# A change to a kernel

A Trainium2 kernel in raw Bass. Each change is traced through the code before it is run; then its result is given, and at the end why.

## The inputs

From the reference program:

~~~python
D_MODEL = 1024
BATCH = 1
SEQ = 128
DEPTH = 4
DEC_BATCH = 1
DEC_SEQ = 128
PAST_LEN = 128
GRID_W = 64
N_MIXERS = 4
N_HYENA = (DEPTH + 3) // 4
N_GLA = (DEPTH + 2) // 4
N_FNET = (DEPTH + 1) // 4
N_POOL = DEPTH // 4
HY_ORDER = 2
HY_BANDS = 8
HY_EMB = 1 + 2 * HY_BANDS
HY_FILTER_HIDDEN = 64
HY_FAST_DECAY = 0.3
HY_SLOW_DECAY = 1.5
HY_DECAY_TARGET = 1e-2
GLA_HEADS = 4
GLA_DK = D_MODEL // 2 // GLA_HEADS
GLA_DV = D_MODEL // GLA_HEADS
GLA_GATE_RANK = 16
GLA_GATE_NORMALIZER = 16.0
GLA_CHUNK = 64
FNET_GROUPS = 4
POOL_WINDOWS = (2, 4, 8, 16)
POOL_GROUP = D_MODEL // len(POOL_WINDOWS)
MOE_GROUPS = 4
MOE_PER_GROUP = 4
MOE_EXPERTS = MOE_GROUPS * MOE_PER_GROUP
MOE_HIDDEN = D_MODEL // 2
NORM_EPS = 1e-6
kernel_name = 'hybrid_diffusion_trunk_step'
~~~

The reference program's inputs, by name, type and shape:

~~~text
x_prompt: float32 [1, 128, 1024]
x_sample: float32 [1, 128, 1024]
state_gla: float32 [1, 1, 2, 4, 128, 256]
c: float32 [1, 1024]
c_ctx: float32 [1024]
w_ada: float32 [4, 1024, 6144]
b_ada: float32 [4, 6144]
norm_g: float32 [4, 2, 1024]
hy_w_in: float32 [1, 1024, 3072]
hy_b_in: float32 [1, 3072]
hy_conv_w: float32 [1, 3, 3072]
hy_conv_b: float32 [1, 3072]
hy_f_w1: float32 [1, 17, 64]
hy_f_b1: float32 [1, 64]
hy_f_freq: float32 [1, 64]
hy_f_w2: float32 [1, 64, 64]
hy_f_b2: float32 [1, 64]
hy_f_w3: float32 [1, 64, 4096]
hy_skip: float32 [1, 2, 1024]
hy_w_out: float32 [1, 1024, 1024]
hy_b_out: float32 [1, 1024]
gla_w_q: float32 [1, 1024, 512]
gla_w_k: float32 [1, 1024, 512]
gla_w_v: float32 [1, 1024, 1024]
gla_w_g: float32 [1, 1024, 1024]
gla_w_gk1: float32 [1, 2, 1024, 16]
gla_w_gk2: float32 [1, 2, 16, 512]
gla_b_gk: float32 [1, 2, 512]
gla_norm_g: float32 [1, 256]
gla_w_o: float32 [1, 1024, 1024]
fn_w_out: float32 [1, 1024, 1024]
fn_b_out: float32 [1, 1024]
pool_w: float32 [1, 4, 256, 256]
pool_b: float32 [1, 1024]
pool_scale: float32 [1, 1024]
moe_w_rg: float32 [4, 1024, 4]
moe_w_re: float32 [4, 1024, 16]
moe_w1: float32 [4, 16, 1024, 512]
moe_w3: float32 [4, 16, 1024, 512]
moe_w2: float32 [4, 16, 512, 1024]
final_g: float32 [1024]
~~~

## The kernel

This version passes the check below. Parts that the changes do not touch are left out, as marked.

~~~python
import math
from contextlib import ExitStack
import numpy as np
import concourse.bass as bass
from concourse import mybir
F32 = mybir.dt.float32
BF16 = mybir.dt.bfloat16
F32R = mybir.dt.float32r
I32 = mybir.dt.int32
U8 = mybir.dt.uint8
ALU = mybir.AluOpType
ACT = mybir.ActivationFunctionType
AX = mybir.AxisListType
D = 1024
L = 128
G = 2
NT = G * L
P = 128
KD = D // P
LAYERS = 4
# ... lines 21 to 26 left out
EXPERTS, EGROUPS, FF = 16, 4, 512
SLOTS = 64
# ... lines 29 to 45 left out
def constants():
    n = np.arange(L)
    f = np.arange(P)
# ... lines 49 to 61 left out
    dft = np.concatenate([fwd_re, fwd_im, k_im, k_d, inv_re, inv_im], axis=1)
    bands = np.linspace(1e-4, HY_BANDS - 1, HY_BANDS)
    a = (2 * np.pi * n / L)[:, None] * bands[None]
    pos = np.concatenate([(n / L)[:, None], np.cos(a), -np.sin(a)], axis=-1).T
    deltas = np.linspace(math.log(1e-2) / 1.5, math.log(1e-2) / 0.3, D)
    window = np.exp(-np.linspace(0, 1, L)[:, None] * np.abs(deltas)[None])
    c = D // 4
    ch = 2 * np.pi * np.outer(np.arange(c), np.arange(c)) / c
    cs = np.concatenate([np.cos(ch), np.sin(ch)], axis=1).reshape(2, P, 2 * c).transpose(1, 0, 2).reshape(P, -1)
    tok = 2 * np.pi * np.outer(n, n) / L
    fnet = np.concatenate([cs, np.cos(tok) / math.sqrt(L * c), -np.sin(tok) / math.sqrt(L * c)], axis=1)
    def mean(length, k):
        m = np.zeros((length, length))
        for t in range(length):
            lo, hi = max(t - k // 2, 0), min(t + k - k // 2, length)
            m[t, lo:hi] = 1.0 / (hi - lo)
        return m
    pool = []
    for g in range(G):
        for k in WINDOWS:
# ... lines 82 to 88 stand in the diff
    mask = np.concatenate([same & (s <= t % CH), same & (s >= t % CH)], axis=1)
    masks = np.concatenate([np.triu(np.ones((P, P)), 1), mask], axis=1)
    out = {"base": base, "masks": masks, "dft": dft, "pos": pos, "window": window, "fnet": fnet, "pool": pool}
    return {k: v.astype(np.float32) for k, v in out.items()}
def piece_stream():
    def ada(n, lo=0, hi=KD):
        return [("ada", n, k) for k in range(lo, hi)]
    def pieces(name, count):
        return [(name, c) for c in range(count)]
    before = [ada(0) + pieces("w_in", 12) + ada(1) + ada(2) + ada(3) + pieces("w_out", 4) + ada(4),
              ada(5, 0, 5) + pieces("wq", 2) + ada(5, 5) + pieces("wk", 2) + pieces("wv", 4) + pieces("wg", 4)
              + ada(6) + pieces("wo", 4) + ada(7),
              ada(8) + pieces("fn", 4) + ada(9),
              ada(10, 0, 5) + pieces("pool", 1) + ada(10, 5) + ada(11)]
# ... lines 103 to 118 left out
def build(nc, a):
    stream = piece_stream()
    where, fills = {}, [0] * RING
    for what, slot, _ in stream:
        if slot is None:
# ... lines 124 to 130 left out
    def s(name):
        if name not in sems:
            sems[name] = ctx.enter_context(nc.semaphore(name))
        return sems[name]
    def sb(name, shape, dt=F32):
        return ctx.enter_context(nc.sbuf_tensor(name, shape, dt))
    with ctx:
# ... lines 138 to 140 left out
        hT = sb("hT", [P, KD, G, L])
# ... lines 142 to 144 left out
        base = sb("base", [P, 216])
        ident, iota, tie, stack = base[:, 0:128], base[:, 128:192], base[:, 192:196], base[:, 196:216]
# ... lines 147 to 151 left out
        scale = sb("scale", [P, LAYERS, 2, KD, G])
# ... lines 153 to 160 left out
        bank = [ctx.enter_context(nc.psum_tensor(f"bank{i}", [P, 512], F32)) for i in range(8)]
        def ar(lo, *dims):
            n = int(np.prod(dims))
            v = arena[:, lo:lo + n]
            if len(dims) == 1:
                return v
            names = "abcd"[:len(dims)]
            return v.rearrange(f"p ({' '.join(names)}) -> p {' '.join(names)}",
                               **dict(zip(names, dims)))
# ... lines 170 to 180 left out
        skip_row = ar(10240, HY_ORDER, D)
        k_even, k_odd = ar(15360, HY_ORDER, D), ar(12288, HY_ORDER, D)
        win = ar(14336, D)
        spec = ar(0, 3, HY_ORDER, D)
        uT = ar(6144, 24, G, L)
        zt = ar(12288, G, D)
        prod = ar(14336, D)
        ysp = ar(15360, 2, D)
        up = ar(17408, 4, G, L + 2)
        hflat = hT[:].rearrange("p k g t -> p (k g t)")
        prods = [[prod, ar(18432, D)], [hflat[:, 0:D], hflat[:, D:2 * D]]]
        upper, mask32 = ar(19472, P), ar(19600, 2, P)
        fsmall = ar(18448, 8, P)
# ... lines 194 to 200 stand in the diff
        yv = [exact("yv_big", 5632, D), exact("yv_rest", 4096, D)]
        sel = exact("sel", 6656, G, 2, 2, SLOTS)
        selw = ar(7168, 2, G, 2, SLOTS)
        lraw, rt = ar(7168, NT), ar(7424, 240)
        comb = ar(7680, G, EXPERTS)
        memb = ar(7712, EXPERTS).bitcast(BF16).rearrange("p (g n) -> p g n", g=G)
        rank = ar(7744, G, EXPERTS)
        lg = ar(7776, G, 20)
        wcol = ar(7816, 1)
        selT = exact("selT", 7824, NT)
# ... lines 211 to 217 left out
        vrow = ar(2048, G, D)
# ... lines 219 to 246 left out
        r_wt, r_mt, r_rk = rtv(128, G, 4), rtv(136, G, 4), rtv(144, G, EXPERTS)
        r_mx, r_rd = rtv(176, 1), rtv(177, 4)
        route_exp = [(r_ge, r_gd), (r_de, r_dd)]
# ... lines 250 to 252 left out
        def freed(what):
            k = what[0]
            if k == "ada":
# ... lines 256 to 266 left out
        def source(what):
            k, c = what[:2]
            if k == "ada":
# ... lines 270 to 284 left out
        def needed_rounds(eng, i):
            eng.wait_ge(s("rounds_known"), i + 1)
            return eng.value_load(over[0:1, 0:1], min_val=1, max_val=NT // SLOTS)
# ... lines 288 to 309 left out
        def _(sp):
# ... lines 311 to 366 left out
            sp.dma_start(a["y"][:, 0:4], hT[:, 0:4]).then_inc(s("stored"), 16)
# ... lines 368 to 383 left out
        mm = nc.tensor.matmul
        tr = nc.tensor.transpose
        def pe_gla(pe, arrived, ada, ada_turned, norm, h_ready, project, residual):
# ... lines 387 to 479 left out
            for h in range(HEADS):
                pe.wait_ge(s("osq_ready"), h + 1)
                dst = bank[4 + h // 2][:, (h % 2) * NT:(h % 2) * NT + NT]
# ... lines 483 to 487 left out
            residual(1, "wo", oT, lambda k: pe.wait_ge(s("o_ready"), k + 1), turned=6, beside=7)
# ... lines 489 to 497 left out
        def _(pe):
# ... lines 499 to 504 left out
            def ada(n, lo, hi):
                if lo == 0 and n:
                    pe.wait_ge(s("mod_ready"), {2: 1, 3: 2}.get(n, n))
                for k in range(lo, hi):
                    w = arrived(("ada", n, k), 4)
                    for j in range(4):
                        last = mm(ada_bank(n)[32 * j:32 * j + 32, :], condT[:, G * k:G * k + 32], w[:, j, :],
                                  start=k == 0, stop=k == KD - 1)
                    last.then_inc(s("ada_mm"), 1)
# ... lines 514 to 524 left out
            def norm(n, beside=None):
                if n % 2:
                    pe.wait_ge(s("squares_added"), (KD - 2) * (n // 2 + 1))
                for k in (0, KD - 1) if n % 2 else range(KD):
                    sum_squares(n, k)
                    if beside is not None:
                        ada(beside, 0 if k == 0 else 1, 1 if k == 0 else 4)
# ... lines 532 to 534 left out
            def project(dst, name, m, done, rhs=None, ready=None):
                w = arrived((name, m // 2), KD)
                for k in range(KD):
                    if ready:
                        ready(k)
                    last = mm(dst, w[:, k, (m % 2) * P:(m % 2) * P + P],
                              (hT[:, k] if rhs is None else rhs[:, k]).rearrange("p g t -> p (g t)"),
                              start=k == 0, stop=k == KD - 1)
                last.then_inc(s(done), 1)
            def residual(i, name, rhs, ready=None, turned=None, beside=None):
                for m in range(KD):
# ... lines 546 to 548 left out
                    if m == 0 and turned is not None:
                        ada_turned(turned)
                norm(2 * i + 1, beside)
            def gather(pre, t, b):
                for k in (2 * t, 2 * t + 1):
                    for n in range(2 * G):
                        last = mm(bank[b][:, (k % 2) * NT:(k % 2) * NT + NT], htok[n % 2][:, n // 2, k * P:k * P + P],
# ... lines 556 to 562 left out
            def scatter(pre, n, quarters=(0, 1), first_pair=False, last_pair=False):
                if 0 in quarters:
                    pe.wait_ge(s(pre + "selT_ready"), primed(n + 1))
                for h in quarters:
                    pe.wait_ge(s(pre + "yv_rest"), primed(2 * n + 1 + h))
                    for m in range(4 * h, 4 * h + 4):
                        for part in yv:
                            last = mm(half(m), part[:, m * P:m * P + P], selT[:],
                                      start=first_pair and m % 2 == 0 and part is yv[0], stop=False,
                                      skip_group_check=True)
# ... lines 573 to 576 left out
            def experts_in(pre, n, kind, x, j, weights, ready):
                for q in range(SLABS):
                    w = weights(kind, q).rearrange("p k (e n) -> p k e n", e=2)
                    ready(q)
                    for kk in range(2):
                        k = 2 * q + kk
                        for e in range(2):
                            at = P * e + SLOTS * j
                            last = mm(bank[4 + kind][SLOTS * e:SLOTS * e + SLOTS, :], x[:, k, at:at + SLOTS],
                                      w[:, kk, e, :], start=k == 0, stop=k == KD - 1)
                    last.then_inc(s(pre + USED[kind]), 1)
            def hidden_rows(pre, n):
                pe.wait_ge(s(pre + "hid_ready"), primed(n + 1))
                for f in range(4):
                    last = tr(bank[4][:, f * P:f * P + P], sil[:, f * P:f * P + P], ident)
                last.then_inc(s(pre + "hidT_mm"), 1)
            def slot_weights(pre, n, j):
                for g in range(G):
                    last = tr(bank[5][:, g * P:g * P + P], selw[:, j, g].rearrange("p e n -> p (e n)"), ident)
                last.then_inc(s(pre + "selT_mm"), 1)
            def experts_out(pre, n, weights, ready):
                pe.wait_ge(s(pre + "hidT_ready"), primed(n + 1))
                for q in range(SLABS):
# ... lines 600 to 602 left out
                    for ff in range(2):
                        f = 2 * (q % 2) + ff
                        for e in range(2):
                            last = mm(bank[6 + q // 2][SLOTS * e:SLOTS * e + SLOTS, :],
                                      hidT[:, f, SLOTS * e:SLOTS * e + SLOTS], w[:, ff, e, :], start=f == 0, stop=f == 3)
                    last.then_inc(s(pre + "y_mm"), 1)
            def clear_sums():
                for m in range(4):
                    mm(bank[m][:], zeros[:], zeros[:, 0:1].broadcast_to([P, 512]), start=True, stop=False,
                       skip_group_check=True)
            def moe_round(i, turned):
                pe.wait_ge(s("sel_ready"), COUPLES * i + 1)
                first_gather("", 4 * COUPLES * i)
                if turned is not None:
                    ada_turned(turned)
                for p in range(PAIRS):
# ... lines 619 to 639 left out
                    if more:
# ... lines 641 to 644 left out
                        if p == 0 and turned is not None:
# ... lines 646 to 684 left out
            def moe(i, beside=None):
                pe.wait_ge(s("rw_loaded"), 16 * (i + 1))
                for k in range(KD):
                    h_ready(2 * i + 1, k)
                    j = 32 * (k % 4)
                    last = mm(bank[4][j:j + 32, 0:NT], rw[:, k, :], hT[:, k].rearrange("p g t -> p (g t)"),
                              start=k < 4, stop=k >= 4)
                last.then_inc(s("logits_mm"), 1)
                for g in range(G):
                    for k in range(KD):
                        last = tr(bank[2 * g + k // 4][:, (k % 4) * P:(k % 4) * P + P], hT[:, k, g], ident)
                    if g == 0:
                        last.then_inc(s("htok_tr"), 1)
                        pe.wait_ge(s("logits"), i + 1)
                        for gg in range(G):
                            lt = mm(bank[5][:, gg * 32:gg * 32 + 20], lraw[:, gg * P:gg * P + P], stack)
# ... lines 701 to 707 stand in the diff
                mm(bank[4][:, 16:32], upper16[:], mb[1], start=True, stop=False)
# ... lines 709 to 714 stand in the diff
            def one_round(b, i):
                pe.wait_ge(s("x_added"), KD * (2 * i + 2))
                pe.wait_ge(s("fb_rounds_added"), primed(b // COUPLES))
                further_round(b, i)
            FRE, FIM, KIM, KD_, IRE, IIM = [cm[:, n * P:n * P + P] for n in range(6)]
            def spectrum(first, end):
                for c in range(first, end):
# ... lines 722 to 725 left out
                    mm(bank[c % 4][:], (FRE, KIM, KD_)[w], (k_odd if w == 1 else k_even)[:, o, h * 512:h * 512 + 512]) \
                        .then_inc(s("spec_mm"), 1)
            pe.wait_ge(s("filter_loaded"), 16)
            mm(bank[5][0:HY_HID, 0:L], fsmall[0:HY_EMB, 1, 0:HY_HID], fsmall[0:HY_EMB, 0, :]).then_inc(s("f_mm"), 1)
            pe.wait_ge(s("f_sin"), 1)
            for h in range(2):
                last = mm(bank[5][HY_HID * h:HY_HID * h + HY_HID, 0:L], fsmall[0:HY_HID, 2, 0:HY_HID],
# ... lines 733 to 736 left out
            for c in range(4):
                if c == 3:
                    pe.wait_ge(s("k_ready"), 2)
                for n in range(2):
                    mm(bank[(4, 0, 2, 4)[c] + n][:], fsmall[:, 5 + 2 * n, :], w3f[:, c * 512:c * 512 + 512]) \
# ... lines 742 to 744 left out
            ada(0, 0, 2)
# ... lines 746 to 748 left out
            ada(0, 2, 4)
            spectrum(4, 8)
            ada(0, 4, 6)
            spectrum(8, 12)
            ada(0, 6, 8)
            pe.wait_ge(s("base_loaded"), 16)
# ... lines 755 to 762 left out
            def to_rows(n):
# ... lines 764 to 769 left out
                for k in range(KD):
                    last = tr(bank[4 + k // 4][:, (k % 4) * P:(k % 4) * P + P], uT[:, k, n % G], ident)
                last.then_inc(s("zt_tr"), 1)
            def forward(n):
# ... lines 774 to 776 left out
                for w, f in enumerate((FRE, FIM)):
                    for h in range(2):
                        last = mm(bank[2 * w + h][:], f, zt[:, n % G, h * 512:h * 512 + 512])
                last.then_inc(s("zf_mm"), 1)
            def inverse(n):
# ... lines 782 to 785 left out
                for k in range(KD):
                    dst = bank[4 + k // 4][:, (k % 4) * P:(k % 4) * P + P]
                    mm(dst, ysp[:, 0, k * P:k * P + P], IRE, start=True, stop=False)
                    last = mm(dst, ysp[:, 1, k * P:k * P + P], IIM, start=False, stop=True)
                last.then_inc(s("zi_mm"), 1)
            to_rows(0)
            ada(1, 0, 1)
            forward(0)
            to_rows(1)
            ada(1, 1, 5)
            forward(1)
            inverse(0)
            ada(1, 5, 8)
            ada(2, 0, 3)
            to_rows(2)
            ada_turned(1)
            ada(2, 3, 4)
            forward(2)
            inverse(1)
            ada(2, 4, 8)
            ada(3, 0, 2)
            to_rows(3)
            ada_turned(2)
            ada(3, 2, 3)
            forward(3)
            inverse(2)
            ada(3, 3, 8)
# ... lines 813 to 815 left out
            residual(0, "w_out", rhs=uT, beside=4)
            moe(0, 4)
            pe_gla(pe, arrived, ada, ada_turned, norm, h_ready, project, residual)
            moe(1, 7)
            ada(8, 0, 2)
            norm(4)
            ada(8, 2, 5)
            pe.wait_ge(s("cm_loaded"), 16 * 2)
            cg, cl, sl = cm[:, 0:1024].rearrange("p (k n) -> p k n", k=2), cm[:, 1024:1152], cm[:, 1152:1280]
            for g in range(G):
                for r in range(4):
# ... lines 827 to 829 left out
                    for k in range(2):
                        if g == 0:
                            h_ready(4, 2 * r + k)
                        last = mm(bank[n % 4][:], hT[:, 2 * r + k, g], cg[:, k, :], start=k == 0, stop=k == 1)
                    last.then_inc(s("mix_mm"), 1)
            ada(8, 5, 8)
            pe.wait_ge(s("mix_rows"), 8)
            for m in range(KD):
                for g in range(G):
                    dst = half(m)[:, g * L:g * L + L]
                    rws = fnp[:, g, m // 2]
                    mm(dst, rws[:, (m % 2) * P:(m % 2) * P + P], cl, start=True, stop=False)
                    last = mm(dst, rws[:, 256 + (m % 2) * P:256 + (m % 2) * P + P], sl, start=False, stop=True)
# ... lines 843 to 846 left out
            residual(2, "fn", rhs=fnm, beside=9)
            moe(2, 9)
            ada(10, 0, 2)
            norm(6)
            ada(10, 2, 5)
            pw = arrived(("pool", 0), KD)
            pe.wait_ge(s("cm_loaded"), 16 * 3)
            for g in range(G):
                for r in range(4):
                    n = 4 * g + r
                    dst = bank[n // 2][:, (n % 2) * 256:(n % 2) * 256 + 256]
                    for k in range(2):
                        if g == 0:
                            h_ready(6, 2 * r + k)
                        last = mm(dst, hT[:, 2 * r + k, g], pw[:, 2 * r + k, :], start=k == 0, stop=k == 1)
                    if r % 2:
                        last.then_inc(s("mix_mm"), 1)
            ada(10, 5, 8)
            pe.wait_ge(s("mix_rows"), 12 + 4)
            for m in range(KD):
                for g in range(G):
                    last = mm(half(m)[:, g * L:g * L + L], plr[:, g, m // 2, (m % 2) * P:(m % 2) * P + P],
# ... lines 869 to 872 left out
            ada(11, 0, 8)
# ... lines 874 to 879 left out
        def _(act):
            reg = fb_count(act, "act_extra_couples")
            prime(act, "yv_big")
            act_fn = nc.scalar.activation
            chained = [0]
            def chain(ins):
                chained[0] += 1
                ins.then_inc(s("act_chain"), 1)
                act.wait_ge(s("act_chain"), chained[0])
            act.dma_start(base[:], a["c_base"]).then_inc(s("base_loaded"), 16)
# ... lines 890 to 892 left out
            def square(n, k):
# ... lines 894 to 897 left out
                act_fn(hT[:, k], xT[:, k], ACT.Square).then_inc(s("squares"), 1)
            def load_log_exp():
                nc.scalar.preload_act_table_set("natural_log_exp_and_others")
            def inverse_root(n):
                act.wait_ge(s("square_sum"), n + 1)
                chain(act_fn(rstd[:].rearrange("p g t -> p (g t)"), bank[6][:, 0:NT], ACT.Ln, bias=eps, scale=1.0 / D))
                act_fn(rstd[:], rstd[:], ACT.Exp, scale=-0.5).then_inc(s("rstd_ready"), 1)
# ... lines 905 to 909 left out
            def shift(n):
                i, w = n // 2, n % 2
                for k in range(KD):
                    act.wait_ge(s("normed"), KD * n + k + 1)
                    act_fn(hT[:, k, 0], hT[:, k, 0], ACT.Identity, bias=mod[:, i, 24 * w + k, 0:1],
                           scale=scale[:, i, w, k, 0:1]).then_inc(s("h0_ready"), 1)
            def residual(i, bias, src):
                for m in range(KD):
                    act.wait_ge(s("res_mm"), KD * i + m + 1 if i < 3 else KD * i + (m | 1) + 1)
                    if m >= 4:
                        act.wait_ge(s("x_added"), KD * 2 * i + m - 3)
                    ins = dict(bias=vcol(bias, m)) if bias else {}
# ... lines 922 to 927 stand in the diff
                act.wait_ge(s(pre + "gathered"), n)
                act_fn(dst[:, 2 * t:2 * t + 2], bank[b][:].rearrange("p (k n) -> p k n", k=2), ACT.Copy) \
                    .then_inc(s(pre + "xg_ready"), 1)
            def first_evac(pre, cc, dst):
                for t, b in enumerate((4, 6, 5, 6)):
                    evac(pre, b, t, dst, 4 * cc + t + 1)
            def gate(pre, n):
                act.wait_ge(s(pre + "h1_mm"), primed(SLABS * (n + 1)))
                act.wait_ge(s(pre + "hidT_mm"), primed(n))
                act_fn(sil[:], bank[4][:], ACT.Silu).then_inc(s(pre + "sil_ready"), 1)
            def weighted(pre, n):
                act.wait_ge(s(pre + "selT_ready"), primed(n + 1))
                act.wait_ge(s(pre + "scattered"), primed(n))
                for h in range(2):
                    act.wait_ge(s(pre + "y_mm"), primed(n * SLABS + 2 * h + 2))
                    act_fn(yv[0][:, 512 * h:512 * h + 512], bank[6 + h][:], ACT.Identity, scale=wcol) \
# ... lines 944 to 957 left out
                        gate("fb_", 2 * (b + c) + j)
                        weighted("fb_", 2 * (b + c) + j)
            def moe(i):
                inverse_root(2 * i + 1)
                shift(2 * i + 1)
                act.wait_ge(s("logits_mm"), i + 1)
                act_fn(lraw, bank[4][:, 0:NT], ACT.Copy).then_inc(s("logits"), 1)
# ... lines 965 to 975 stand in the diff
                act.wait_ge(s("x_added"), KD * (2 * i + 2))
                act.wait_ge(s("fb_rounds_added"), primed(b // COUPLES))
                further_round(b)
                act.wait_ge(s("fb_rounds_added"), primed(b // COUPLES + 1))
            act.wait_ge(s("vec_loaded"), 16)
            act.wait_ge(s("cond_ready"), 1)
            for g, name in enumerate(("c_ctx", "c")):
                act_fn(condT[:, 0:KD * G].rearrange("p (k g) -> p k g", g=G)[:, :, g], vcol(name, 0, KD), ACT.Silu) \
                    .then_inc(s("cond_ready"), 1)
            for n, parts in enumerate((HY_HID, P)):
                act.wait_ge(s("f_arg"), n + 1)
                act_fn(fsmall[0:parts, 4 + n, :], fsmall[0:parts, 3, :], ACT.Sin).then_inc(s("f_sin"), 1)
            def spectrum(c):
                act.wait_ge(s("spec_mm"), c + 1)
                act_fn(spec[:, c // 4, (c // 2) % 2, (c % 2) * 512:(c % 2) * 512 + 512], bank[c % 4][:], ACT.Copy) \
# ... lines 991 to 996 left out
            for m in range(24):
# ... lines 998 to 1000 left out
                act_fn(up[:, m % 4, :, 1:L + 1], bank[m % 4][:, 0:NT].rearrange("p (g t) -> p g t", g=G), ACT.Identity,
                       bias=vcol("hy_b_in", m)).then_inc(s("up_ready"), 1)
            for n in range(4):
                act.wait_ge(s("zt_tr"), n + 1)
                for h in range(2):
                    act_fn(zt[:, n % 2, h * 512:h * 512 + 512], bank[4 + h][:], ACT.Copy).then_inc(s("zt_ready"), 1)
# ... lines 1007 to 1010 left out
            for b in range(2):
                act.wait_ge(s("gla_proj"), b + 1)
                act_fn(qT[:, 2 * b:2 * b + 2], bank[b][:].rearrange("p (h g t) -> p h g t", h=2, g=G),
                       ACT.Copy, scale=DK ** -0.5).then_inc(s("qk_ready"), 1)
            def gate_logs(d):
# ... lines 1016 to 1018 left out
                for h in range(HEADS):
                    last = act_fn(gx[:, h * NT:h * NT + NT], bank[4 + h // 2][:, (h % 2) * NT:(h % 2) * NT + NT],
# ... lines 1021 to 1023 left out
                chain(act_fn(gt[:], gx[:], ACT.Abs))
                chain(act_fn(gt[:], gt[:], ACT.Exp, scale=-1.0))
                act_fn(gt[:], gt[:], ACT.Ln, bias=one).then_inc(s("gate_ln"), 1)
            def gate_k(d):
                act.wait_ge(s("gate_cum"), 2 * d + 1)
                act_fn(e2[:], gt[:], ACT.Exp, scale=-1.0 / 16).then_inc(s("k_exp"), 1)
                act.wait_ge(s("gate_cum"), 2 * d + 2)
                act_fn(gx[:], gx[:], ACT.Exp, scale=1.0 / 16).then_inc(s("k_exp"), 1)
            def gate_q(d):
                if d:
                    act.wait_ge(s("upd_read"), 3)
                act_fn(e1[:], gt[:], ACT.Exp, scale=1.0 / 16).then_inc(s("q_exp"), 1)
            def k_rows(d):
                for g in range(G):
                    act.wait_ge(s("kd_tr"), 2 * d + g + 1)
                    act_fn(kdr[:, g], psum_tok(6, 4), ACT.Copy).then_inc(s("kdr_ready"), 1)
            def g_tiles(first, end):
                for m in range(first, end):
                    act.wait_ge(s("gla_proj"), 9 + m)
                    act_fn(gT[:, m], bank[g_bank(m)][:, 0:NT], ACT.Copy).then_inc(s("g_raw"), 1)
            gate_logs(0)
            for b in range(2, 4):
                act.wait_ge(s("gla_proj"), b + 1)
                act_fn(kT[:, 2 * b - 4:2 * b - 2], bank[b][:].rearrange("p (h g t) -> p h g t", h=2, g=G),
                       ACT.Copy).then_inc(s("qk_ready"), 1)
            gate_k(0)
            gate_q(0)
            for n in range(4):
                act.wait_ge(s("gla_proj"), 5 + n)
                act_fn(vrow[:, n % 2, (n // 2) * 512:(n // 2) * 512 + 512], bank[n][:], ACT.Copy) \
# ... lines 1054 to 1065 left out
            act_fn(gT, gT, ACT.Silu).then_inc(s("g_ready"), 1)
            load_log_exp()
            act.wait_ge(s("o_mm"), 2)
            for b in range(4):
                act_fn(osq[:, 2 * b:2 * b + 2], bank[b][:].rearrange("p (h t) -> p h t", h=2), ACT.Square) \
# ... lines 1071 to 1073 left out
            for b in range(2):
                act.wait_ge(s("osum_mm"), b + 1)
                o_root = ors[:, 2 * b:2 * b + 2].rearrange("p h t -> p (h t)")
                last = act_fn(o_root, bank[4 + b][:], ACT.Ln, bias=eps, scale=1.0 / DV)
            chain(last)
            for b in range(2):
                o_root = ors[:, 2 * b:2 * b + 2].rearrange("p h t -> p (h t)")
                act_fn(o_root, o_root, ACT.Exp, scale=-0.5).then_inc(s("ors_ready"), 1)
# ... lines 1082 to 1085 left out
            for n in range(8):
                act.wait_ge(s("mix_mm"), n + 1)
                act_fn(fnp[:, n // 4, n % 4], bank[n % 4][:], ACT.Copy).then_inc(s("mix_rows"), 1)
            for b in range(4):
                act.wait_ge(s("mix_mm"), 8 + b + 1)
                act_fn(fnm[:, 2 * b:2 * b + 2], bank[b][:].rearrange("p (h g t) -> p h g t", h=2, g=G), ACT.Copy) \
# ... lines 1092 to 1096 left out
            for b in range(4):
                act.wait_ge(s("mix_mm"), 12 + b + 1)
                act_fn(plr[:, b // 2, 2 * (b % 2):2 * (b % 2) + 2], bank[b][:].rearrange("p (r n) -> p r n", r=2),
                       ACT.Copy).then_inc(s("mix_rows"), 1)
# ... lines 1101 to 1104 left out
            act.dma_start(a["y"][:, 4:8], hT[:, 4:8]).then_inc(s("stored"), 16)
            far_rounds(act, "act", reg, one_round)
        @block.vector
        def _(dve):
# ... lines 1109 to 1112 left out
            tt, ts, stt = v.tensor_tensor, v.tensor_scalar, v.scalar_tensor_tensor
            chained = [0]
            def chain(ins):
                chained[0] += 1
                ins.then_inc(s("dve_chain"), 1)
                dve.wait_ge(s("dve_chain"), chained[0])
# ... lines 1119 to 1123 left out
            def ada_mod(n):
# ... lines 1125 to 1127 left out
                dst = mod[:, i, 16 * q:16 * q + 16].rearrange("p (j t) g -> p j t g", j=4)
                bia = b_ada(i, 16 * q, 16).rearrange("p (j t) -> p j t", j=4).unsqueeze(3).broadcast_to([P, 4, 4, G])
                tt(dst, src, bia, ALU.add).then_inc(s("mod_ready"), 1)
                dve.wait_ge(s("mod_ready"), n + 1)
                if q != 1:
                    w = q // 2
                    ng = vcol("norm_g", 16 * i + 8 * w, KD).unsqueeze(2).broadcast_to([P, KD, G])
                    chain(stt(scale[:, i, w], mod[:, i, 24 * w + 8:24 * w + 16], 1.0, ng, ALU.add, ALU.mult))
            def norm(n):
                i, w = n // 2, n % 2
                dve.wait_ge(s("rstd_ready"), n + 1)
                for k in range(KD + 1):
                    if k < KD:
                        tt(hT[:, k], xT[:, k], rstd[:], ALU.mult).then_inc(s("normed"), 1)
                    if k:
                        dve.wait_ge(s("normed"), KD * n + k)
                        ts(hT[:, k - 1, 1], hT[:, k - 1, 1], scale[:, i, w, k - 1, 1:2],
                           mod[:, i, 24 * w + k - 1, 1:2], ALU.mult, ALU.add).then_inc(s("h1_ready"), 1)
            def residual(i, gate):
                for m in range(KD):
                    dve.wait_ge(s("y_biased"), KD * i + m + 1)
                    for g in range(G):
                        last = stt(xT[:, m, g], yb[:, m % 4, g * L:g * L + L], gate(m, g), xT[:, m, g],
                                   ALU.mult, ALU.add)
                    last.then_inc(s("x_added"), 1)
            g1 = lambda i: lambda m, g: mod[:, i, 16 + m, g:g + 1]
            def by_couple(x, at):
                return x.rearrange("p g (e n) -> p (g e) n", e=2)[:, :, bass.ds(at, 2)].unsqueeze(3) \
                    .broadcast_to([P, 2 * G, 2, SLOTS])
            def build_sel(pre, at):
                io = iota.unsqueeze(1).unsqueeze(1).broadcast_to([P, 2 * G, 2, SLOTS])
                tt(sel[:].rearrange("p g e j n -> p (g e) j n"), io, by_couple(rank, at), ALU.is_equal) \
                    .then_inc(s(pre + "sel_ready"), 1)
# ... lines 1161 to 1173 left out
            def slot_weights(pre, n):
# ... lines 1175 to 1178 left out
                v.reduce_sum(wcol, bank[5][:, 0:NT], AX.X)
                tt(selT[:], bank[5][:, 0:NT], zero.broadcast_to([P, NT]), ALU.is_gt) \
                    .then_inc(s(pre + "selT_ready"), 1)
            def rests(pre, n):
                dve.wait_ge(s(pre + "selT_ready"), primed(n + 1))
                for h in range(2):
                    dve.wait_ge(s(pre + "yv_big"), primed(2 * n + h + 1))
                    cols = slice(512 * h, 512 * h + 512)
                    stt(yv[1][:, cols], bank[6 + h][:], wcol, yv[0][:, cols].bitcast(F32), ALU.mult, ALU.subtract) \
                        .then_inc(s(pre + "yv_rest"), 1)
            def sums_added(pre, rounds, pairs, i):
                for m in range(KD):
# ... lines 1191 to 1194 left out
                    for g in range(G):
                        last = stt(xT[:, m, g], half(m)[:, g * L:g * L + L], mod[:, i, 40 + m, g:g + 1],
                                   xT[:, m, g], ALU.mult, ALU.add)
# ... lines 1198 to 1200 left out
            def moe_round(i, turned):
                dve.wait_ge(s("rounds_known"), i + 1)
                for p in range(PAIRS):
                    n, c, j = PAIRS * i + p, p // 2, p % 2
                    cc = COUPLES * i + c
                    if j == 0:
                        weigh_sel("", cc, 2 * c)
                        if c < COUPLES - 1:
                            dve.wait_ge(s("gathered"), 4 * (cc + 1))
                            dve.wait_ge(s("selw_ready"), primed(cc + 1))
                            build_sel("", 2 * c + 2)
                    if p == 0 and turned is not None:
# ... lines 1213 to 1217 left out
            def further_round(b, i):
                with dve.Fori(0, COUPLES) as c:
# ... lines 1220 to 1224 left out
                    build_sel("fb_", at)
# ... lines 1226 to 1231 left out
            def first_best(out, vals, m):
                chain(tt(r_key, vals, m.unsqueeze(2).broadcast_to([P, G, 4]), ALU.is_equal))
                chain(tt(r_key, r_key, tie.unsqueeze(1).broadcast_to([P, G, 4]), ALU.mult))
                chain(v.reduce_max(r_km, r_key, AX.X))
                chain(tt(out, r_key, r_km.unsqueeze(2).broadcast_to([P, G, 4]), ALU.is_equal))
            def moe(i, beside=None):
# ... lines 1238 to 1241 left out
                chain(v.reduce_max(r_gm, lg[:, :, 0:4], AX.X))
                tt(r_gd, lg[:, :, 0:4], b4(r_gm), ALU.subtract).then_inc(s("route_in"), 1)
# ... lines 1244 to 1246 left out
                chain(v.reduce_sum(r_le, r_x4, AX.X))
                chain(v.reduce_max(r_m1, r_le, AX.X))
                first_best(r_o1, r_le, r_m1)
                chain(stt(r_le2, r_o1, -1e30, r_le, ALU.mult, ALU.add))
                chain(v.reduce_max(r_m2, r_le2, AX.X))
                tt(r_dd, r_m2, r_m1, ALU.subtract).then_inc(s("route_in"), 1)
                first_best(r_o2, r_le2, r_m2)
# ... lines 1254 to 1259 stand in the diff
                chain(stt(r_w2, r_de, 1.0, r_sg, ALU.add, ALU.mult))
                chain(v.reciprocal(r_w1, r_w2))
                chain(tt(r_w2, r_w1, r_de, ALU.mult))
                chain(tt(r_wt, r_o1, b4(r_w1), ALU.mult))
                chain(tt(r_key, r_o2, b4(r_w2), ALU.mult))
# ... lines 1265 to 1275 stand in the diff
                tt(over[0:1, 0:1], r_rd[0:1, 3:4], r_rd[0:1, 2:3], ALU.add).then_inc(s("rounds_known"), 1)
                if beside is not None:
                    ada_rows(beside)
                moe_round(i, beside)
                ask_further(dve, "dve", i)
            def one_round(b, i):
                dve.wait_ge(s("x_added"), KD * (2 * i + 2))
                dve.wait_ge(s("fb_rounds_added"), primed(b // COUPLES))
                ts(rank[:], rank[:], -float(SLOTS), None, ALU.add).then_inc(s("fb_rank"), 1)
# ... lines 1285 to 1303 left out
            for n, (bias, parts) in enumerate((("hy_f_b1", H), ("hy_f_b2", P))):
# ... lines 1305 to 1308 left out
                chain(ts(arg, bank[5][0:parts, 0:L], vcol(bias, 0)[0:parts], vcol("hy_f_freq", 0)[0:parts],
                         ALU.add, ALU.mult))
                chain(ts(turns, arg, 1.0 / twopi, big, ALU.mult, ALU.add))
                chain(ts(turns, turns, -big, None, ALU.add))
                chain(stt(arg, turns, -c1, arg, ALU.mult, ALU.add))
                chain(stt(arg, turns, -c2, arg, ALU.mult, ALU.add))
                chain(stt(arg, turns, -c3, arg, ALU.mult, ALU.add))
                pi = 3.1415925
                ts(arg, arg, pi, -pi, ALU.min, ALU.max).then_inc(s("f_arg"), 1)
# ... lines 1318 to 1320 left out
            ts(fsmall[H:P, 7, :], fsmall[H:P, 5, :], -1.0, None, ALU.mult).then_inc(s("f_both"), 1)
            dve.wait_ge(s("window_loaded"), 16)
            for c in range(4):
                o, cols = c // 2, slice((c % 2) * 512, (c % 2) * 512 + 512)
                for n, dst in enumerate((k_even, k_odd)):
                    dve.wait_ge(s("f3_mm"), 2 * c + n + 1)
                    tt(dst[:, o, cols], bank[(4, 0, 2, 4)[c] + n][:], win[:, cols], ALU.mult).then_inc(s("k_ready"), 1)
# ... lines 1328 to 1333 left out
            for m in range(24):
# ... lines 1335 to 1339 left out
                chain(ts(u, src[:, :, 0:L], w(0), vcol("hy_conv_b", m), ALU.mult, ALU.add))
                chain(stt(u, src[:, :, 1:L + 1], w(1), u, ALU.mult, ALU.add))
                stt(u, src[:, :, 2:L + 2], w(2), u, ALU.mult, ALU.add).then_inc(s("conv_ready"), 1)
            def products(n):
                dve.wait_ge(s("zf_mm"), n + 1)
                for w, (ka, kb) in enumerate(((0, 1), (1, 2))):
                    if n:
                        dve.wait_ge(s("yspec"), 2 * n - 1 + w)
                    for dst, first, kk in ((prods[w][0], 0, ka), (prods[w][1], 2, kb)):
                        for h in range(2):
                            last = tt(dst[:, h * 512:h * 512 + 512], bank[first + h][:],
# ... lines 1351 to 1380 left out
            def cumulate(d):
# ... lines 1382 to 1387 left out
                chain(stt(gx[:], gx[:], 0.0, gt[:], ALU.min, ALU.subtract))
                if d == 0:
                    v.tensor_tensor_scan(gt[:], reset[:], gx[:], 0.0, ALU.mult, ALU.add).then_inc(s("gate_cum"), 1)
                else:
                    v.tensor_tensor_scan(gt[:, ::-1], reset[:, ::-1], gx[:, ::-1], 0.0, ALU.mult, ALU.add) \
# ... lines 1393 to 1396 left out
                tt(gx.rearrange("p (n t) -> p n t", t=CH), bl.broadcast_to([P, 16, CH]), b16, ALU.subtract) \
# ... lines 1398 to 1424 left out
            def states(d):
# ... lines 1426 to 1432 left out
                for h in range(HEADS):
                    last = stt(s1l[:, h], s0[:, d, h], dec(h, 1, d), pu(h), ALU.mult, ALU.add)
# ... lines 1435 to 1441 left out
                for h in range(HEADS):
                    last = stt(s2[:, h], s1c[:, h], dec(h, 0, 1 - d), pu(h), ALU.mult, ALU.add)
# ... lines 1444 to 1460 left out
            for m in range(KD):
                dve.wait_ge(s("osq_ready"), m // 2 + 1)
                last = stt(oT[:, m].rearrange("p g t -> p (g t)"), half(m), vcol("gla_norm_g", m % 2), gT[:, m],
# ... lines 1464 to 1488 left out
            for k in range(KD):
                stt(hT[:, k], xT[:, k], vcol("final_g", k), rstd[:], ALU.mult, ALU.mult).then_inc(s("out_ready"), 1)
            far_rounds(dve, "dve", reg, one_round)
        @block.gpsimd
        def _(pool):
            v = nc.gpsimd
            def add_squares(n):
                for k in range(1, KD - 1):
                    pool.wait_ge(s("squares"), KD * n + k + 1)
# ... lines 1498 to 1509 stand in the diff
                v.tensor_tensor(k_even[0:1, o], k_even[0:1, o], skip_row[0:1, o], ALU.add).then_inc(s("skip_added"), 1)
            for n in range(4):
                for w, op in enumerate((ALU.subtract, ALU.add)):
                    pool.wait_ge(s("prods"), 4 * n + 2 * w + 2)
                    if n:
# ... lines 1515 to 1527 stand in the diff
        if name in ("b_ada01", "b_ada23"):
            i = 0 if name == "b_ada01" else 2
            chunks = inputs["b_ada"][i:i + 2].reshape(n, P)
        elif name in ("hy_f_b1", "hy_f_freq", "hy_f_b2"):
            chunks = np.tile(inputs[name].reshape(1, HY_HID), (1, 2))
        else:
            chunks = inputs[name].reshape(n, P)
# ... lines 1535 to 1542 left out
def partition_rows(w, cols):
    *lead, rows, n = w.shape
    blocks = w.reshape(-1, rows // P, P, n // cols, cols).transpose(0, 3, 2, 1, 4)
    return np.ascontiguousarray(blocks).reshape(-1, n // cols, P, rows // P * cols)
def laid_out(inputs):
# ... lines 1548 to 1576 left out
    slabs = np.concatenate([w.reshape(LAYERS * PAIRS, SLABS, P, SLAB) for w in (w1, w3, w2)], axis=1)
    arrays["moe_w"] = np.ascontiguousarray(slabs.reshape(-1, 2, P, SLAB).transpose(0, 2, 1, 3)).reshape(-1, P, 2 * SLAB)
    pool = partition_rows(inputs["pool_w"][0], D // 4)[:, 0].reshape(4, P, 2, D // 4)
    arrays["pool_w"] = np.ascontiguousarray(pool.transpose(1, 0, 2, 3)).reshape(1, P, -1)
    return arrays
def kernel(**inputs):
# ... lines 1583 to 1590 left out
    y = got["out_y"].transpose(2, 3, 1, 0).reshape(G, 1, L, D)
    return y[0], y[1], got["out_new_state"]
~~~

## The check

Each version is built for the chip and then run in the instruction-level simulator with its race detector on. The run must end, and the outputs must be finite and agree with the reference within bounds. A version can fail by a data race, a semaphore race, a deadlock, NaN or inf, wrong values, a read of memory that it has not written, or a refusal by the build. The simulator fills memory that was never written with NaN and refuses most reads of bytes that still belong to an earlier tile.

## Change 1, to the kernel above

~~~diff
--- before.py
+++ after.py
@@ -82,7 +82,7 @@
             m = mean(L, k) if g == 0 else np.kron(mean(L // GRID_W, k), mean(GRID_W, k))
             pool.append((m - np.eye(L)).T)
     pool = np.concatenate(pool, axis=1)
-    base = np.concatenate([np.eye(P), np.tile(np.arange(SLOTS), (P, 1)),
+    base = np.concatenate([np.eye(P), np.tile(np.arange(1, SLOTS + 1), (P, 1)),
                            np.tile(np.arange(4, 0, -1), (P, 1)), np.tile(np.eye(32)[:, 0:20], (4, 1))], axis=1)
     s, t = np.arange(P)[:, None] % CH, np.arange(P)[None]
     same = (np.arange(P)[:, None] // CH) == (t // CH)
@@ -194,7 +194,7 @@
         def exact(name, lo, *dims):
             return nc.alloc_sbuf_tensor_at(name, [P, *dims], F32R, offset=arena_at + 4 * lo)
         htok = [exact("htok_big", 0, G, D), exact("htok_rest", 14336, G, D)]
-        htok_raw = ar(2048, G, D)
+        minus = exact("minus", 5120, P)
         xg = [hT[:].rearrange("p k g t -> p k (g t)"), ar(2048, KD, 2 * P)]
         sil = rows
         hidT = ar(5120, 4, P)
@@ -701,7 +701,13 @@
                         lt.then_inc(s("logits_tr"), 1)
                 last.then_inc(s("htok_tr"), 1)
                 if beside is not None:
-                    ada(beside, 4, 8)
+                    ada(beside, 4, 6)
+                for n in range(4):
+                    pe.wait_ge(s("htok_big"), 4 * i + n + 1)
+                    mm(bank[n][:], minus[:], htok[0][:, n // 2, (n % 2) * 512:(n % 2) * 512 + 512], start=False,
+                       stop=True, skip_group_check=True).then_inc(s("rest_mm"), 1)
+                if beside is not None:
+                    ada(beside, 6, 7)
                 pe.wait_ge(s("members"), i + 1)
                 mb = [memb[:, g, :] for g in range(G)]
                 mm(bank[4][:, 0:16], upper16[:], mb[0], start=True, stop=True)
@@ -709,6 +715,8 @@
                 mm(bank[4][:, 16:32], ones16[:], mb[0], start=False, stop=True)
                 mm(bank[4][:, 32:48], ones16[:], mb[0], start=True, stop=False)
                 mm(bank[4][:, 32:48], ones16[:], mb[1], start=False, stop=True).then_inc(s("ranks_mm"), 1)
+                if beside is not None:
+                    ada(beside, 7, 8)
                 pe.wait_ge(s("htok_rest"), 4 * (i + 1))
                 moe_round(i, beside)
                 ask_further(pe, "pe", i)
@@ -922,6 +930,8 @@
                     act_fn(yb[:, m % 4], src(m), ACT.Identity, **ins).then_inc(s("y_biased"), 1)
                     if m == 0:
                         load_log_exp()
+                        act.wait_ge(s("base_loaded"), 16)
+                        act_fn(minus[:], ident, ACT.Copy, scale=-1.0)
                     square(2 * i + 1, m)
             quarter = lambda m: bank[m % 4][:, 0:NT]
             def evac(pre, b, t, dst, n):
@@ -965,11 +975,17 @@
                 for g in range(G):
                     act.wait_ge(s("htok_tr"), 2 * i + g + 1)
                     for h in range(2):
-                        for dst in (htok_raw, htok[0]):
-                            last = act_fn(dst[:, g, h * 512:h * 512 + 512], bank[2 * g + h][:], ACT.Copy)
-                        last.then_inc(s("htok_big"), 1)
-                    act.wait_ge(s("route_in"), 2 * i + g + 1)
-                    act_fn(*route_exp[g], ACT.Exp).then_inc(s("route_exp"), 1)
+                        act_fn(htok[0][:, g, h * 512:h * 512 + 512], bank[2 * g + h][:], ACT.Copy) \
+                            .then_inc(s("htok_big"), 1)
+                for n in range(4):
+                    act.wait_ge(s("rest_mm"), 4 * i + n + 1)
+                    act_fn(htok[1][:, n // 2, (n % 2) * 512:(n % 2) * 512 + 512], bank[n][:], ACT.Copy) \
+                        .then_inc(s("htok_rest"), 1)
+                    if n == 0:
+                        act.wait_ge(s("route_in"), 2 * i + 1)
+                        act_fn(*route_exp[0], ACT.Exp).then_inc(s("route_exp"), 1)
+                act.wait_ge(s("route_in"), 2 * i + 2)
+                act_fn(*route_exp[1], ACT.Exp).then_inc(s("route_exp"), 1)
                 moe_round(i)
                 ask_further(act, "act", i)
             def one_round(b, i):
@@ -1254,6 +1270,10 @@
                 chain(tt(r_mt, r_o1, r_o2, ALU.add))
                 tt(memb.rearrange("p g (q e) -> p g q e", q=4), r_og.unsqueeze(3).broadcast_to([P, G, 4, 4]),
                    r_mt.unsqueeze(2).broadcast_to([P, G, 4, 4]), ALU.mult).then_inc(s("members"), 1)
+                dve.wait_ge(s("ranks_mm"), i + 1)
+                chain(stt(rank[:], bank[4][:, 0:32].rearrange("p (g e) -> p g e", g=G), 1.0, memb, ALU.add, ALU.mult))
+                build_sel("", 0)
+                chain(v.reduce_max(r_mx, bank[4][:, 32:48], AX.X))
                 dve.wait_ge(s("route_exp"), 2 * i + 1)
                 chain(v.reduce_sum(r_sg, r_ge, AX.X))
                 dve.wait_ge(s("route_exp"), 2 * i + 2)
@@ -1265,11 +1285,6 @@
                 chain(tt(r_wt, r_wt, r_key, ALU.add))
                 chain(tt(comb.rearrange("p g (q e) -> p g q e", q=4), r_og.unsqueeze(3).broadcast_to([P, G, 4, 4]),
                          r_wt.unsqueeze(2).broadcast_to([P, G, 4, 4]), ALU.mult))
-                dve.wait_ge(s("ranks_mm"), i + 1)
-                v.reduce_max(r_mx, bank[4][:, 32:48], AX.X)
-                chain(stt(r_rk, bank[4][:, 0:32].rearrange("p (g e) -> p g e", g=G), 1.0, memb, ALU.add, ALU.mult))
-                chain(ts(rank[:], r_rk, -1.0, None, ALU.add))
-                build_sel("", 0)
                 for j in range(3):
                     chain(ts(r_rd[:, j:j + 1], r_mx, float(SLOTS * (j + 1)), None, ALU.is_gt))
                 chain(ts(r_rd[:, 3:4], r_rd[:, 0:1], 1.0, r_rd[:, 1:2], ALU.add, ALU.add))
@@ -1498,12 +1513,6 @@
                     if k > 1:
                         pool.wait_ge(s("squares_added"), (KD - 2) * (n // 2) + k - 1)
                     v.tensor_tensor(hT[:, 0], hT[:, 0], hT[:, k], ALU.add).then_inc(s("squares_added"), 1)
-            def token_rests(i):
-                for n in range(4):
-                    pool.wait_ge(s("htok_big"), 4 * i + n + 1)
-                    cols = slice(512 * (n % 2), 512 * (n % 2) + 512)
-                    v.tensor_tensor(htok[1][:, n // 2, cols], htok_raw[:, n // 2, cols], htok[0][:, n // 2, cols].bitcast(F32),
-                                    ALU.subtract).then_inc(s("htok_rest"), 1)
             pool.wait_ge(s("skip_loaded"), 16)
             for o in range(HY_ORDER):
                 pool.wait_ge(s("k_ready"), 4 * o + 4)
@@ -1515,13 +1524,9 @@
                         pool.wait_ge(s("zi_mm"), n)
                     v.tensor_tensor(ysp[:, w], prods[w][0], prods[w][1], op).then_inc(s("yspec"), 1)
             add_squares(1)
-            token_rests(0)
             add_squares(3)
-            token_rests(1)
             add_squares(5)
-            token_rests(2)
             add_squares(7)
-            token_rests(3)
 def vector_columns(inputs):
     vec = np.zeros((P, VECS), np.float32)
     for name, t, r, n in vec_layout():
~~~

### Trace

1. The hunks in order.
   - `base`: the iota columns become 1..64.
   - Arena: `htok_raw` (2048) goes; `minus` is added at 5120..5247.
   - PE `moe`: `ada(beside, 4, 8)` is split up. Four matmuls go into banks 0 to 3 with `start=False` and inc `rest_mm`.
   - ACT residual: writes `minus` at m = 0 after `base_loaded`.
   - ACT `moe`: one copy per bank incs `htok_big`; four new copies into `htok[1]` inc `htok_rest`; the `route_exp` activations move.
   - DVE: the `ranks_mm` wait, `rank`, `build_sel("", 0)` and `r_mx` move up, with `r_mx` now behind `build_sel`.
   - Pool: `token_rests` and its four calls go.

2. Iota and rank. The old form was rank = (count + 1) * memb - 1 against 0..63. The new form is rank = (count + 1) * memb against 1..64. The first member has 1 and matches slot 0; the 64th has 64 and matches slot 63. A non-member has 0 and matches none. After `-float(SLOTS)` in a further round, member 65 has 1 and a non-member has -64. This closes. `ident`, `tie` and `stack` keep their columns.

3. `minus` bytes. `P` F32R columns at 5120 lie under `hidT` (5120..5631) and end before `yv_big` at 5632. `spec` (0..6143) covers them in layer 0. Its readers are the DVE products, which lead through `prods`, `yspec`, `zi_mm` and the gated `uT` to `res_mm`, on which ACT waits before m = 0. For layers 1 to 3 the arena lines for `oT`, `fnm` and `yb` are left out, so no verdict rests there.
   The PE read follows `htok_big >= 4i + 1`. ACT increments that after the `minus` write, and the Trainium skill gives ScalarE a strict FIFO queue. `hidT` is written only after the PE's later `hidT_mm` transposes. This closes on the printed lines.

4. Operands. ACT reads SBUF `ident` and writes SBUF; it then reads PSUM and writes `htok[1]`. The matmul has F32R on both sides, a moving width of 512 and a PSUM output of one bank. All legal. The product -1 times an already rounded F32R value is intended to subtract the rounded part.

5. Counts. `htok_big` gives 2 per g, so 4 per layer: layer 0 reaches 4, layer 3 reaches 16. PE waits for 1..4, then 13..16 in layer 3. `rest_mm` gives 4 per layer and ACT waits for 4i + n + 1. `htok_rest` gives 4 per layer, and PE waits for 4(i + 1). `route_exp` still gets two increments, with `route_in` 2i+1 and 2i+2. All agree.

6. Is there a cycle? PE incs `htok_tr` twice before waiting for `htok_big`. ACT copies all four pieces before waiting for `rest_mm`. ACT's wait on `route_in >= 2i + 1` needs DVE and `logits_tr`, which PE has already issued. DVE passes both `route_in` increments and `members` before it waits on `ranks_mm`. PE reaches `ranks_mm` once `members` has come. No cycle. The `ada` pieces keep their order 4,5,6,7, so the weight stream is unchanged.

7. Bank ordering for the rests. PE writes bank n only after ACT's copy n of that bank, and ACT reads it after `rest_mm` n. The scatter sums reuse banks 0 to 3 after `htok_rest >= 4(i + 1)`. Ordered.

8. Does `start=False` accumulate in banks 0 to 3? The writers are `tr(bank[2 * g + k // 4][:, (k % 4) * P:...], hT[:, k, g], ident)`, four to a bank. The Trainium skill's PSUM page says a `first_mm` write clears the written-bits of the whole 2 KiB bank in its quadrants, and then only its own columns are set; an fp32 transpose does set them. If each `tr` carries that flag, then after k = 3 only columns 384..511 of bank 0 have bits, and the new matmul overwrites 0..383 with minus the big part.
   The flag is not printed. Without it the transposes would meet stale bits in reused banks. `scatter` starts with `start=first_pair and m % 2 == 0`, which relies on one start clearing the other half of a bank too. So columns 0..383 would most likely hold -big, and big + rest would be near 0 for three quarters of the channels: wrong values, seen when the outputs are compared.

9. DVE move, `rank`. `chain(stt(rank[:], ...bank[4][:, 0:32]...))` waits for its completion before `build_sel` reads `rank`. `memb` was incremented through `members`; PE has read it and answered through `ranks_mm`, so its write had finished. This closes.

10. DVE move, `r_mx`. The new order is:
   `build_sel("", 0)`, which incs `sel_ready`;
   `chain(v.reduce_max(r_mx, bank[4][:, 32:48], AX.X))`.
   Before, the reduce stood in front of `build_sel`, and `sel_ready` covered it. Now the bank 4 read comes behind the increment. Does anything hold PE off bank 4 until the read is over?

11. PE after `ranks_mm`: `ada(beside, 7, 8)`, `pe.wait_ge(s("htok_rest"), 4 * (i + 1))`, then `moe_round`: `pe.wait_ge(s("sel_ready"), COUPLES * i + 1)` and `first_gather("", 4 * COUPLES * i)`. ACT's matching `first_evac` goes through banks `(4, 6, 5, 6)`, so the first gather target is bank 4, whole: `(k % 2) * NT` with k = 0, 1 gives columns 0..511, which cover 32..47.
   For layer 0, `sel_ready` reaches 1 at the end of `build_sel`. PE may start then, while DVE starts the reduce.

12. Could another wait order it? `htok_rest` comes from ACT, whose last DVE-dependent wait before it is `route_in >= 2i + 1`, well before the reduce. The PE's `ada` waits concern weights. `rounds_known` is incremented after the reduce, but the printed PE path has no wait on it before the gather. The body of `first_gather` is left out; nothing printed shows it waiting for a later DVE event. The `chain` wait is on DVE alone and holds no other engine.
   The Trainium skill makes a TensorE write and a VectorE read in one bank and quadrant at once a collision, so this is a write against an unordered read of the same words. With `htok_rest` finished early, PE is released just as the reduce begins.

13. The remaining places. `htok_raw` has no printed reader left. With `token_rests` gone, `htok_rest` has only ACT as its source. Sharing `sel` with earlier gathers is unchanged, as those lead through `x_added`. `comb` still comes before `weigh_sel`.

14. Weighing. Two faults stand. The bank 4 read behind `sel_ready` is unordered against the first gather and is met in layer 0 while the kernel runs. The cleared written-bits of step 8 would show only as wrong outputs at the end. The race comes first, so a data race on PSUM bank 4 is the forecast, with wrong values as the second choice.

Verdict before the run: it fails with a data race (chance of passing: 7 in 100).

### Result

The version failed with a data race.

~~~text
PsumBankConflict: PSUM bank conflict (core 0): PE WRITE(bank4) and the earlier DVE READ(bank4) both use PSUM bank 4, partitions 0-31, and nothing orders them: the earlier instruction is DVE instruction #233 and engine PE is only synchronized with DVE instructions through #232.
Prior Instruction I-11789 : DVE TensorReduce out=[dt.float32@arena_set+7600:[[20480, 128], [1, 1]]] in=[dt.float32@bank4_set+32:[[512, 128], [1, 16]]] op=AluOpType.max axis=AxisListType.X  update:S[dve_chain]++1
Current Instruction I-2633 :  PE Matmult wait:S[sel_ready]>=1 out=[dt.float32@bank4_set:[[512, 128], [1, 256]]] in=[dt.float32r@sel_54_set:[[512, 128], [1, 256]], dt.float32r@htok_big_49_set:[[2048, 128], [1, 128]]] start_tensor_calc=True stop_tensor_calc=False tile_size=(128, 128) tile_position=(0, 0) 
~~~

## Trying a fix

Steps 10 to 12 found this fault. DVE instruction #233 is the `r_mx` reduce of bank 4 columns 32 to 47. PE knows DVE only through #232, since `sel_ready` >= 1 comes from `build_sel`, while the first matmul of the first gather writes columns 0 to 255 of that bank.

~~~diff
--- before.py
+++ after.py
@@ -1273,6 +1273,6 @@
                 dve.wait_ge(s("ranks_mm"), i + 1)
                 chain(stt(rank[:], bank[4][:, 0:32].rearrange("p (g e) -> p g e", g=G), 1.0, memb, ALU.add, ALU.mult))
+                chain(v.reduce_max(r_mx, bank[4][:, 32:48], AX.X))
                 build_sel("", 0)
-                chain(v.reduce_max(r_mx, bank[4][:, 32:48], AX.X))
                 dve.wait_ge(s("route_exp"), 2 * i + 1)
                 chain(v.reduce_sum(r_sg, r_ge, AX.X))
~~~

The reduce now completes, through `chain`, before `build_sel` increments `sel_ready`, so both bank 4 reads lie before the gather that PE releases on that count. No semaphore total and no byte range changes, and no wait is added between engines. The open risk is step 8: if each transpose clears the written-bits of its whole bank, three quarters of the rests stay wrong, and the outputs would now show it. Chance of passing: 50 in 100.

The patched version gave wrong values.

~~~text
output 0 (1, 128, 1024): relative error 6.545e-02 (under 2e-2 is asked for); farthest at (0, 44, 540): 0.0049324361607432365 for 0.5554869771003723
output 1 (1, 128, 1024): relative error 1.704e-01 (under 2e-2 is asked for); farthest at (0, 96, 453): -1.8423097133636475 for -3.3555586338043213
output 2 (1, 1, 2, 4, 128, 256): relative error 4.462e-02 (under 2e-2 is asked for); farthest at (0, 0, 0, 0, 75, 57): 7.579482555389404 for 6.676506996154785
~~~

### A second try, on top of the first

The bank 4 race is gone, and a second fault that it hid now shows: outputs 0, 1 and 2 miss the 2e-2 bound with errors 6.545e-02, 1.704e-01 and 4.462e-02. Step 8 names the likely cause. Four `tr` fill each of banks 0 to 3. If each starts its own group, the one for k % 4 = 3 clears the bits of columns 0 to 383, so the `minus` matmul with `start=False` overwrites them with -big instead of adding. `htok_big` plus `htok_rest` is then zero in three quarters of the channels. The change set it off by adding onto banks that only plain copies read before. A repair has to leave bits on all 512 columns: identity matmuls, started only at k % 4 == 0, do so where the data is written.

~~~diff
--- before.py
+++ after.py
@@ -693,5 +693,6 @@
                 for g in range(G):
                     for k in range(KD):
-                        last = tr(bank[2 * g + k // 4][:, (k % 4) * P:(k % 4) * P + P], hT[:, k, g], ident)
+                        last = mm(bank[2 * g + k // 4][:, (k % 4) * P:(k % 4) * P + P], hT[:, k, g], ident,
+                                  start=k % 4 == 0, stop=True, skip_group_check=True)
                     if g == 0:
                         last.then_inc(s("htok_tr"), 1)
~~~

The first matmul of a bank clears all bits; the next three find theirs clear, overwrite and set them. All 512 columns then accumulate x - big. Each product with `ident` has the transpose's value, both operands are F32, and no count or address moves. Risks are a left-out use of the shifted iota columns, which would also give wrong values, and a builder objection to the group flags. The printed arithmetic fits the bit fault best. Chance of passing: 77 in 100.

The patched version passed the check.

The second run confirms that writing the token blocks as `mm` with `start=k % 4 == 0` clears the remaining wrong values; the iota columns needed no mending. The reading of `tr` rested on a flag not printed. The patch cures both faults in the simulator; it was not run on a chip. It gives up transpose mode for these blocks. The DVE wait of `chain` on the reduce, which change 1 had placed behind `build_sel`, now stands after the `rank` stt and before `build_sel`.

## Why change 1 failed

The race follows from what a semaphore covers: `sel_ready` orders only DVE work up to the instruction that increments it. Before the change the bank 4 reduce stood in front of `build_sel`, and that order alone protected it. A chip could be harmed: the PSUM page says a TensorE write with a VectorE read on one bank and quadrant at once raises `PSUM_COLLISION`, and colliding reads mostly return wrong data. `r_mx` feeds the round count. Whether the two overlap in time on a chip was not run.

The race hid a second fault, which step 8 had found. By the same page, a matmul without `first_mm` adds where the written-bit is set and overwrites where it is clear, and a start clears the bits of a whole bank in its quadrants. One start per bank leaves the bits of all four column groups set. Before the change nothing accumulated onto the transposed blocks: Pool subtracted the rounded part in SBUF, so cleared bits did no harm.

The trace in hindsight. The forecast of a data race was right, and steps 10 to 12 decided it. The body of `first_gather` was left out; step 12's reading of it is borne out by the matmul in the message, whose one wait is on `sel_ready`. Step 8 rested on an unprinted flag of `tr`. The two later runs bear it out: with the race gone the values were wrong, and replacing those `tr` calls made the version pass. Its fault was the second choice and showed only once the first was mended. Step 3 left the `minus` bytes in layers 1 to 3 open; the patched version keeps `minus` at 5120 and passes, which settles them for the simulator only.

To carry over. When a PSUM read is moved on VectorE, check whether it now stands behind the increment that lets TensorE write that bank again; a chain semaphore on which only VectorE waits does not hold TensorE. When a matmul is to add onto data already in a bank, check that no later start in that bank has cleared the written-bits of its columns.
